# A change to a kernel

A Trainium2 kernel in Tile for eight cores. Each change is traced through the code before it is run; then its result is given, and at the end why.

## The inputs

From the reference program:

~~~python
D_MODEL = 2048
BATCH = 1
SEQ = 256
DEPTH = 1
D_CONV = 512
N_CONV_GROUPS = 4
D_ATT = 1024
N_HEADS = 8
HEAD_DIM = 128
D_CFM = 512
N_CFM_GROUPS = 4
D_MIX = D_CONV + D_ATT + D_CFM
D_IN = 3 * D_CONV + 3 * D_ATT + 2 * D_CFM
SHORT_CONV_W = 3
CFM_CONV_W = 31
MOBA_BLOCK = 256
MOBA_TOPK = 3
Q_CHUNK = 64
N_GROUPS = 4
EXPERTS_PER_GROUP = 8
N_EXPERTS = N_GROUPS * EXPERTS_PER_GROUP
TOPK_IN_GROUP = 2
D_EXPERT = 512
ROW_BLOCK = 128
EPS = 1e-6
NEG = -1e30
kernel_name = 'hymba_parallel_conv_moba_conformer_hmoe'
_drawn_inputs = setup_float32
def setup_float32(seed: int = 0) -> dict:
    key = jax.random.key(0)
    ks = jax.random.split(key, 20)
    L, D = DEPTH, D_MODEL
    def nrm(k, shape, scale):
        return jax.random.normal(k, shape, jnp.float32) * scale
    return {
        'x': nrm(ks[0], (BATCH, SEQ, D), 1.0),
        'norm1_g': 1.0 + nrm(ks[1], (L, D), 0.01),
        'w_in': nrm(ks[2], (L, D, D_IN), D ** -0.5),
        'conv_a_w': nrm(ks[3], (L, SHORT_CONV_W, D_CONV), SHORT_CONV_W ** -0.5),
        'conv_c_w': nrm(ks[4], (L, CFM_CONV_W, D_CFM), CFM_CONV_W ** -0.5),
        'conv_c_b': nrm(ks[5], (L, D_CFM), 0.01),
        'ln_c_g': 1.0 + nrm(ks[6], (L, D_CFM), 0.01),
        'ln_c_b': nrm(ks[7], (L, D_CFM), 0.01),
        'w_out': nrm(ks[8], (L, D_MIX, D), D_MIX ** -0.5),
        'norm2_g': 1.0 + nrm(ks[9], (L, D), 0.01),
        'router_g_w': nrm(ks[10], (L, D, N_GROUPS), D ** -0.5),
        'router_g_b': nrm(ks[11], (L, N_GROUPS), 0.01),
        'router_e_w': nrm(ks[12], (L, D, N_EXPERTS), D ** -0.5),
        'router_e_b': nrm(ks[13], (L, N_EXPERTS), 0.01),
        'w_gate': nrm(ks[14], (L, N_EXPERTS, D, D_EXPERT), D ** -0.5),
        'w_up': nrm(ks[15], (L, N_EXPERTS, D, D_EXPERT), D ** -0.5),
        'w_down': nrm(ks[16], (L, N_EXPERTS, D_EXPERT, D), D_EXPERT ** -0.5),
        'final_g': 1.0 + nrm(ks[17], (D,), 0.01),
    }
def setup_float32(seed=0):
    import zlib
    import numpy as np
    out = dict(_drawn_inputs(seed))
    spreads = {}
    factors = {'norm1_g': 2.909,
     'conv_c_b': 3.441,
     'ln_c_g': 14.004,
     'ln_c_b': 49.054,
     'norm2_g': 3.218,
     'router_g_b': 8.883,
     'router_e_b': 19.693,
     'final_g': 180.779}
    for name, (base, spread) in spreads.items():
        noise = np.random.default_rng([zlib.crc32(name.encode()), seed]).standard_normal(out[name].shape)
        drawn = base * np.exp(spread * noise) if base else spread * noise
        out[name] = __import__('jax').numpy.asarray(drawn.astype(out[name].dtype))
    for name, factor in factors.items():
        out[name] = (out[name] * factor).astype(out[name].dtype)
    return out
def setup_inputs():
    return {k: jnp.asarray(v).astype(jnp.bfloat16) for k, v in setup_float32(0).items()}
~~~

## The kernel

This version passes the check below. Parts that the changes do not touch are left out, as marked.

~~~python
import ml_dtypes
import numpy as np
import concourse.bass as bass
from concourse import mybir
BF = mybir.dt.bfloat16
F16 = mybir.dt.float16
F32 = mybir.dt.float32
ALU = mybir.AluOpType
ACTF = mybir.ActivationFunctionType
AX = mybir.AxisListType
AXES = ("core_a", "core_b", "hbm")
EPS = 1e-6
C = 64
NE = 4
def input_shard_spec():
    return {
        "conv_a_w": (None, None, AXES),
        "conv_c_w": (None, None, AXES),
        "conv_c_b": (None, AXES),
        "ln_c_g": (None, AXES),
        "ln_c_b": (None, AXES),
        "w_out": (None, None, AXES),
# ... lines 23 to 27 left out
    }
def _consts(nc):
    p = np.arange(128)
    ident = (p[:, None] == p[None, :]).astype(np.float32)
# ... lines 32 to 36 left out
    iota = np.broadcast_to(np.arange(C, dtype=np.float32), (128, C))
# ... lines 38 to 40 left out
    own = np.zeros((8, 128, 2, 32), np.float32)
# ... lines 42 to 45 left out
    own = own.reshape(8 * 128, 64).astype(ml_dtypes.bfloat16)
    slope = np.zeros((8, 128, 1), np.float32)
    for r in range(8):
        slope[r] = 2.0 ** (-(r + 1))
# ... lines 50 to 53 left out
        nc.inline_tensor(own, name="ktab_own"),
        nc.inline_tensor(slope.reshape(1024, 1), name="ktab_slope"),
    )
def kernel(tc, ins, outs):
    nc = tc.nc
    out = outs[0][0]
    tab_i, tab_b, tab_f, tab_own, tab_slope = _consts(nc)
    sy, act, dve, pool_e, pe = nc.sync, nc.scalar, nc.vector, nc.gpsimd, nc.tensor
    stream = []
    def load(out_ap, in_ap, depth=5):
        i = sy.dma_start(out=out_ap, in_=in_ap)
        if len(stream) >= depth:
            tc.add_manual_dep(
                i.ins,
                stream[-depth].ins.name,
                mybir.DependencyInfo(mybir.DependencyClass.Sync, mybir.DependencyReason.DATA),
                reason="stream depth",
            )
        stream.append(i)
# ... lines 73 to 75 left out
    ):
        st_lg = cst.tile([128, 2, 37], F32, name="lg")
        xn_all = cst.tile([128, 2, 8, 256], BF, name="xn_all")
        identb = cst.tile([128, 128], BF, name="identb")
        tabb = cst.tile([128, 128 + 64 + C], BF, name="tabb")
        tabf = cst.tile([128, 256], F32, name="tabf")
        own = cst.tile([128, 2, 32], BF, name="own")
        slope = cst.tile([128, 1], F32, name="slope")
        gT2 = cst.tile([128, 16], F32, name="gT2")
        rbias = cst.tile([128, 36], BF, name="rbias")
        tri, sel, iota = tabb[:, 0:128], tabb[:, 128:192], tabb[:, 192 : 192 + C]
        identf, grpf = tabf[:, 0:128], tabf[:, 128:256]
        gf = cst.tile([128, 512], BF, name="gf")
        onesb = cst.tile([128, 128], BF, name="onesb")
        onesf = cst.tile([128, 128], F32, name="onesf")
        act.dma_start(out=identb[:], in_=tab_i[:])
        x_sb = wp.tile([128, 2, 2048], BF, name="x_sb", tag="Xg0")
        xv = ins["x"][0].rearrange("(c p) d -> p c d", p=128)
        for q in range(4):
            load(x_sb[:, :, 512 * q : 512 * q + 512], xv[:, :, 512 * q : 512 * q + 512])
        pid_sp = sy.partition_id()
        pid_act = act.partition_id()
        pid_dve = dve.partition_id()
        pid_pool = pool_e.partition_id()
        epst = cst.tile([128, 1], F32, name="epst")
        act.preload_act_table_set("natural_log_exp_and_others")
        pool_e.memset(epst[:], EPS)
        pool_e.memset(onesb[:], 1.0)
        def rsqrt(dst, src, scale, part=slice(0, 128)):
            act.activation(dst, src, ACTF.Ln, bias=epst[part], scale=scale)
            act.activation(dst, dst, ACTF.Exp, scale=-0.5)
        pool_e.memset(onesf[:], 1.0)
        def load_expert(e, slot):
            gs = ins["w_gate"][0, e].rearrange("(p k) f -> p k f", p=128)
            us = ins["w_up"][0, e].rearrange("(p k) f -> p k f", p=128)
            ds_ = ins["w_down"][0, e].rearrange("(k p) f -> p k f", p=128)
            gt, dt_ = [], []
            for q in range(4):
                g = wp.tile([128, 4, 2, 512], BF, name="wgu", tag=f"{slot}g{q}")
                gt.append(g)
                for s in range(2):
                    k0 = 4 * q + 2 * s
                    load(g[:, 2 * s : 2 * s + 2, 0, :], gs[:, k0 : k0 + 2])
                    load(g[:, 2 * s : 2 * s + 2, 1, :], us[:, k0 : k0 + 2])
            for q in range(4):
                d = wp.tile([128, 4, 512], BF, name="wd", tag=f"{slot}d{q}")
                dt_.append(d)
                for s in range(2):
                    load(d[:, 2 * s : 2 * s + 2], ds_[:, 2 * s : 2 * s + 2, 512 * q : 512 * q + 512])
            return gt, dt_
        with tc.sbuf_pool(name="pa", bufs=1) as pa, tc.psum_pool(name="psa", bufs=8) as psp:
            def bank():
                return psp.tile([128, 512], F32, name="bk", tag="bk")
            def bankb():
                return psp.tile([128, 1024], BF, name="bkb", tag="bk")
            ln_src = pa.tile([1, 512], F32, name="ln_src")
            ln_dst = pa.tile([8, 512], F32, name="ln_dst")
            ac_src = pa.tile([128, 2, 256], BF, name="ac_src")
            ac_dst = pa.tile([128, 8, 2, 256], BF, name="ac_dst")
            yb_src = pa.tile([128, 256], F16, name="yb_src")
            yb_dst = pa.tile([128, 8, 256], F16, name="yb_dst")
            st_src = pa.tile([128, 2, 37], F32, name="st_src")
            st_dst = pa.tile([128, 8, 2, 37], F32, name="st_dst")
            xn_src = pa.tile([128, 2, 256], BF, name="xn_src")
# ... lines 140 to 146 left out
            gv = pa.tile([16, 128], BF, name="gv")
            act.dma_start(out=gv[:], in_=ins["norm1_g"][0].rearrange("(k p) -> k p", p=128))
            win = ins["w_in"][0].rearrange("(k p) c -> p k c", p=128)
            w12 = wp.tile([128, 16, 256], BF, name="w12", tag="Xg3")
            wq = wp.tile([128, 16, 128], BF, name="wq", tag="Xd0")
            wk = wp.tile([128, 16, 128], BF, name="wk", tag="Xd1")
            wv = wp.tile([128, 16, 128], BF, name="wv", tag="Xd2")
            wb = wp.tile([128, 16, 64], BF, name="wb", tag="Xd3")
            for dst, off, wid in (
                (w12[:, :, 0:64], 512, 64),
                (w12[:, :, 64:128], 4608, 64),
# ... lines 158 to 160 left out
                (wk[:], 2560, 128),
                (wv[:], 3584, 128),
                (wb[:], 0, 64),
            ):
                for h in range(2):
                    load(dst[:, 8 * h : 8 * h + 8], win[:, 8 * h : 8 * h + 8, bass.ds(pid_sp * wid + off, wid)])
            cw = pa.tile([31, 128], BF, name="cw")
            dve.memset(cw[:], 0.0)
            pool_e.dma_start(out=cw[28:31, 0:64], in_=ins["conv_a_w"][0])
            pool_e.dma_start(out=cw[:, 64:128], in_=ins["conv_c_w"][0])
            cvec = pa.tile([128, 3], BF, name="cvec")
            dve.memset(cvec[:], 0.0)
            for i, n in enumerate(("conv_c_b", "ln_c_g", "ln_c_b")):
                pool_e.dma_start(out=cvec[64:128, i : i + 1], in_=ins[n][0].rearrange("(p o) -> p o", o=1))
            act.dma_start(out=tabf[:], in_=tab_f[:])
            act.dma_start(out=tabb[:], in_=tab_b[:])
            act.dma_start(out=slope[:], in_=tab_slope[bass.ds(pid_act * 128, 128), :])
            for j in range(4):
                act.dma_start(out=gf[32 * j : 32 * j + 32], in_=ins["final_g"][512 * j : 512 * j + 512].rearrange("(o f) -> o f", o=1).to_broadcast([32, 512]))
            act.dma_start(out=own[:], in_=tab_own[bass.ds(pid_act * 128, 128), :].rearrange("p (c m) -> p c m", c=2))
            rw = pa.tile([128, 2, 36], BF, name="rw")
            pool_e.dma_start(out=rw[:, :, 0:4], in_=ins["router_g_w"][0].rearrange("(m p) e -> p m e", p=128))
            pool_e.dma_start(out=rw[:, :, 4:36], in_=ins["router_e_w"][0].rearrange("(m p) e -> p m e", p=128))
            pool_e.dma_start(out=rbias[:, 0:4], in_=ins["router_g_b"][0:1, :].to_broadcast([128, 4]))
            pool_e.dma_start(out=rbias[:, 4:36], in_=ins["router_e_b"][0:1, :].to_broadcast([128, 32]))
            g2l = pa.tile([128, 18], BF, name="g2l")
            pool_e.dma_start(
                out=g2l[:, 0:2],
                in_=ins["norm2_g"][0, bass.ds(pid_pool * 256, 256)].rearrange("(m p) -> p m", p=128),
            )
            pool_e.dma_start(out=g2l[:, 2:18], in_=ins["norm2_g"][0].rearrange("(p k) -> p k", p=128))
            gT = pa.tile([128, 16], F32, name="gT")
            cwT = pa.tile([128, 31], F32, name="cwT")
            cvf = pa.tile([128, 5], F32, name="cvf")
            R = pa.tile([128, 256], F32, name="R")
            hi = wp.tile([128, 16, 256], BF, name="hi", tag="Xg1")
            lo = wp.tile([128, 16, 256], BF, name="lo", tag="Xg2")
            scr = wp.tile([128, 2048], BF, name="scr", tag="Bd3")
            scr2 = wp.tile([128, 2048], BF, name="scr2", tag="Bd2")
            bias = pa.tile([128, 2, 256], F32, name="bias")
            g2f = pa.tile([128, 2], F32, name="g2f")
            rwg = pa.tile([128, 2, 36], F32, name="rwg")
            xl = pa.tile([128, 2, 256], BF, name="xl")
            wac = pa.tile([128, 8, 256], BF, name="wac")
            wyb = pa.tile([128, 8, 256], BF, name="wyb")
# ... lines 206 to 211 left out
            def fpa(name, w=256):
                return pa.tile([128, w], F32, name=name)
            ms = tc.manual_schedule(engines={mybir.EngineType.PE, mybir.EngineType.Activation, mybir.EngineType.DVE, mybir.EngineType.Pool})
            ms.__enter__()
            cbuf = wp.tile([128, 4, 256], F32, name="cbuf", tag="Bd1")
            zbuf = wp.tile([128, 1024], F32, name="zbuf", tag="Bd0")
            zp, dr = zbuf[:, 0:286], zbuf[:, 512:768]
            pT = pa.tile([128, 2, 256], F32, name="pT")
            pool_e.memset(zp[:, 0:30], 0.0)
            pool_e.memset(pT[:, 1, 0:128], 0.0)
            pool_e.tensor_copy(cvf[:, 0:3], cvec[:])
            pool_e.tensor_scalar(cvf[:, 3:5], cvec[:, 1:3], -1.0, None, ALU.mult)
            pool_e.iota(bias[:], [[-128, 2], [1, 256]], base=0, channel_multiplier=-1, allow_small_or_imprecise_dtypes=True)
            pool_e.tensor_scalar(bias[:], bias[:], slope[:], None, ALU.mult)
            pool_e.affine_select(
                out=bias[:], in_=bias[:], pattern=[[128, 2], [-1, 256]], compare_op=ALU.is_ge, fill=-1e30, base=0, channel_multiplier=1
            )
            pool_e.tensor_copy(g2f[:], g2l[:, 0:2])
            pool_e.tensor_copy(gT2[:], g2l[:, 2:18])
            for m in range(2):
                pool_e.tensor_scalar(rwg[:, m], rw[:, m], g2f[:, m : m + 1], None, ALU.mult)
            gps = bankb()
            pe.transpose(gps[:, 0:16], gv[:], identb[0:16, 0:16])
            dve.tensor_copy(gT[:], gps[:, 0:16])
            p1 = bank()
            def xpose(k):
                xt = bankb()
                for c in range(2):
                    pe.transpose(xt[:, c * 128 : c * 128 + 128], x_sb[:, c, 128 * k : 128 * k + 128], identb[:])
                act.activation(hi[:, k], xt[:, 0:256], ACTF.Copy, scale=gT[:, k : k + 1])
                dve.scalar_tensor_tensor(lo[:, k], xt[:, 0:256], gT[:, k : k + 1], hi[:, k], ALU.mult, ALU.subtract)
            def pstep(ps, w, k, mcols=128):
                pe.matmul(ps[0:mcols, 0:256], w[:, k], hi[:, k], start=(k == 0), stop=False)
                pe.matmul(ps[0:mcols, 0:256], w[:, k], lo[:, k], start=False, stop=(k == 15))
            LAG = 5
            for k in range(16 + LAG):
                if k < 16:
                    xpose(k)
                if k >= LAG:
                    pstep(p1, w12[:, :, 0:128], k - LAG)
            ss = pa.tile([128, 2], F32, name="ss")
            rstd = pa.tile([128, 2], F32, name="rstd")
            rstdq = pa.tile([128, 2], F32, name="rstdq")
            act.activation(scr[:], x_sb[:, 0], ACTF.Square, accum_out=ss[:, 0:1])
            dve.scalar_tensor_tensor(scr2[:], x_sb[:, 1], 1.0, x_sb[:, 1], ALU.mult, ALU.mult, accum_out=ss[:, 1:2])
            rsqrt(rstd[:], ss[:], 1.0 / 2048)
            for c in range(2):
                dve.tensor_scalar(dr[:, 128 * c : 128 * c + 128], identf, rstd[:, c : c + 1], None, ALU.mult)
            dve.tensor_scalar(rstdq[:], rstd[:], 128.0**-0.5, None, ALU.mult)
            p2 = bank()
            for k in range(12):
                pstep(p2, w12[:, :, 128:256], k)
            rps = bank()
            pe.matmul(rps[:, 0:256], onesf[:], dr, start=True, stop=True)
            act.copy(R[:], rps[:, 0:256])
            for k in range(12, 16):
                pstep(p2, w12[:, :, 128:256], k)
            cps = bankb()
            pe.transpose(cps[:, 0:31], cw[:], identb[0:31, 0:31])
            act.copy(cwT[:], cps[:, 0:31])
            t1, t2 = fpa("t1"), fpa("t2")
            dve.tensor_tensor(t1[:], p1[:, 0:256], R[:], ALU.mult)
            dve.tensor_tensor(t2[:], p2[:, 0:256], R[:], ALU.mult)
            hp = slice(64, 128)
            act.preload_act_table_set("sigmoid_and_others")
            act.activation(t2[hp], t2[hp], ACTF.Sigmoid)
            act.preload_act_table_set("natural_log_exp_and_others")
            dve.tensor_tensor(zp[:, 30:286], t1[:], t2[:], ALU.mult)
            zz = fpa("zz", 512)
            cv = zz[:, 0:256]
            cv2, cv3 = cbuf[:, 0], cbuf[:, 1]
            ND = 17
            dve.tensor_scalar(cv, zp[:, 30:286], cwT[:, 30:31], cvf[:, 0:1], ALU.mult, ALU.add)
            dve.tensor_scalar(cv2, zp[:, 29:285], cwT[:, 29:30], None, ALU.mult)
            for i, j in enumerate(range(28, 30 - ND, -1)):
                o = cv2 if i % 2 else cv
                dve.scalar_tensor_tensor(o, zp[:, j : j + 256], cwT[:, j : j + 1], o, ALU.mult, ALU.add)
            act.activation(cv3, zp[:, 0:256], ACTF.Copy, scale=cwT[:, 0:1])
            for j in range(1, 31 - ND):
                pr = cbuf[:, 2 + j % 2]
                act.activation(pr, zp[:, j : j + 256], ACTF.Copy, scale=cwT[:, j : j + 1])
                pool_e.tensor_tensor(cv3, cv3, pr, ALU.add)
            dve.tensor_tensor(cv, cv, cv2, ALU.add)
            dve.tensor_tensor(cv, cv, cv3, ALU.add)
            act.activation(zz[hp, 256:512], cv[hp], ACTF.Square)
            eB = load_expert(1, "B")
            pq = bank()
            for k in range(16):
                pstep(pq, wq, k)
            pk = bank()
            for k in range(16):
                pstep(pk, wk, k)
            qT, kT = fpa("qT"), fpa("kT")
            act.copy(qT[:], pq[:, 0:256])
            dve.tensor_tensor(kT[:], pk[:, 0:256], R[:], ALU.mult)
            lps = bank()
            pe.matmul(lps[0:1, :], onesf[hp, 0:1], zz[hp, :], start=True, stop=True)
            act.copy(ln_src[:], lps[0:1, :])
            n = cc.remote_dma_broadcast_einops(ln_dst[:], ln_src[:], remote_sem=s_ln, repeat="R p f -> S (R p) f")
            cc.wait_inc(s_ln, n, acquire=[ln_dst[:]])
            sm = pa.tile([128, 2, 256], F32, name="sm")
            mx = pa.tile([128, 2, 3], F32, name="mx")
            sc = [bank(), bank()]
            for c in range(2):
                wdt = 128 * (c + 1)
                pe.matmul(sc[c][:, 0:wdt], qT[:, 128 * c : 128 * c + 128], kT[:, 0:wdt], start=True, stop=True)
            for c in range(2):
                wdt = 128 * (c + 1)
                s = sm[:, c, 0:wdt]
                dve.scalar_tensor_tensor(s, sc[c][:, 0:wdt], rstdq[:, c : c + 1], bias[:, c, 0:wdt], ALU.mult, ALU.add)
                dve.tensor_reduce(mx[:, c, 0:1], s, AX.X, ALU.max, negate=True)
                act.activation(s, s, ACTF.Exp, bias=mx[:, c, 0:1], accum_out=mx[:, c, 1:2])
            for c in range(2):
                wdt = 128 * (c + 1)
                s = sm[:, c, 0:wdt]
                dve.reciprocal(mx[:, c, 2:3], mx[:, c, 1:2])
                dve.tensor_scalar(s, s, mx[:, c, 2:3], None, ALU.mult)
            v = pa.tile([128, 2, 128], F32, name="v")
            for c in range(2):
                pv = bank()
                for k in range(16):
                    pe.matmul(pv[:, 0:128], hi[:, k, 128 * c : 128 * c + 128], wv[:, k], start=(k == 0), stop=False)
                    pe.matmul(pv[:, 0:128], lo[:, k, 128 * c : 128 * c + 128], wv[:, k], start=False, stop=(k == 15))
                act.activation(v[:, c], pv[:, 0:128], ACTF.Copy, scale=rstd[:, c : c + 1])
            for c in range(2):
                for b in range(c + 1):
                    tp = bank()
                    pe.transpose(tp[:, 0:128], sm[:, c, 128 * b : 128 * b + 128], identf)
                    act.copy(pT[:, b, 128 * c : 128 * c + 128], tp[:, 0:128])
            p3 = bank()
            for k in range(8):
                pstep(p3, wb, k, 64)
            yps = bank()
            pe.matmul(yps[:, 0:256], v[:, 0], pT[:, 0], start=True, stop=False)
            pe.matmul(yps[:, 0:256], v[:, 1], pT[:, 1], start=False, stop=True)
            act.copy(yb_src[:], yps[:, 0:256])
            n = cc.remote_dma_broadcast_einops(yb_dst[:], yb_src[:], remote_sem=s_yb, repeat="R p f -> S p R f")
            cc.wait_inc(s_yb, n, acquire=[yb_dst[:]])
            for k in range(8, 16):
                pstep(p3, wb, k, 64)
            bg, yac = t1, t2
            lsum = bank()
            pe.matmul(lsum[:], onesf[0:8, :], ln_dst[:], start=True, stop=True)
            lw = fpa("lw", 512)
            var, zc = lw[hp, 0:256], lw[hp, 256:512]
            mean = zz[hp, 256:512]
            act.activation(mean, lsum[hp, 0:256], ACTF.Copy, scale=1.0 / 512)
            dve.tensor_tensor(var, mean, mean, ALU.mult)
            dve.scalar_tensor_tensor(var, lsum[hp, 256:512], 1.0 / 512, var, ALU.mult, ALU.subtract)
            dve.tensor_scalar(var, var, 0.0, None, ALU.max)
            dve.tensor_tensor(zc, cv[hp], mean, ALU.subtract)
            rsqrt(var, var, 1.0, hp)
            dve.tensor_tensor(zc, zc, var, ALU.mult)
            act.activation(var, zc, ACTF.Exp, scale=cvf[hp, 3:4], bias=cvf[hp, 4:5])
            dve.tensor_scalar(var, var, 1.0, None, ALU.add)
            dve.reciprocal(var, var)
            dve.tensor_scalar(zc, zc, cvf[hp, 1:2], cvf[hp, 2:3], ALU.mult, ALU.add)
            dve.tensor_tensor(bg[0:64], p3[0:64, 0:256], R[0:64], ALU.mult)
            dve.tensor_tensor(yac[0:64], bg[0:64], cv[0:64], ALU.mult)
            dve.tensor_tensor(yac[hp], zc, var, ALU.mult)
            act.copy(ac_src[:, 0], yac[:])
            dve.tensor_tensor(ac_src[:, 1], yac[:], ac_src[:, 0], ALU.subtract)
            n = cc.remote_dma_broadcast_einops(ac_dst[:], ac_src[:], remote_sem=s_ac, repeat="R p c f -> S p R c f")
            cc.wait_inc(s_ac, n, acquire=[ac_dst[:]])
            xnT = pa.tile([128, 2, 256], F32, name="xnT")
            dve.tensor_copy(xl[:], x_sb[:, :, bass.ds(pid_dve * 256, 256)])
            xps = [bank(), bank()]
            for m in range(2):
                for c in range(2):
                    pe.matmul(xps[m][:, 128 * c : 128 * c + 128], xl[:, c, 128 * m : 128 * m + 128], identb[:], start=(c == 0), stop=False, skip_group_check=True)
            for m in range(2):
                for r in range(8):
                    pe.matmul(xps[m][:, 0:256], wyb[:, r, 128 * m : 128 * m + 128], yb_dst[:, r], start=False, stop=False, skip_group_check=True)
            for m in range(2):
                for r in range(8):
                    for hl in range(2):
                        pe.matmul(xps[m][:, 0:256], wac[:, r, 128 * m : 128 * m + 128], ac_dst[:, r, hl], start=False, stop=(r == 7 and hl == 1), skip_group_check=True)
                if m == 0:
                    act.copy(xnT[:, m], xps[m][:, 0:256])
                else:
                    dve.tensor_copy(xnT[:, m, 0:128], xps[m][:, 0:128])
                    act.copy(xnT[:, m, 128:256], xps[m][:, 128:256])
# ... lines 394 to 414 left out
        ):
            def bank():
                return psp.tile([128, 512], F32, name="bk", tag="bk")
            def bankb():
                return psp.tile([128, 1024], BF, name="bkb", tag="bk")
            eX = load_expert(2, "X")
            eC = load_expert(3, "A")
            experts = [eA, eB, eX, eC]
            lg = st_lg
            rstd2 = pb.tile([128, 2], F32, name="rstd2")
            rsqrt(rstd2[:], lg[:, :, 36], 1.0 / 2048)
            for c in range(2):
                dve.scalar_tensor_tensor(lg[:, c, 0:36], lg[:, c, 0:36], rstd2[:, c : c + 1], rbias[:], ALU.mult, ALU.add)
            gm = pb.tile([128, 2, 1], F32, name="gm")
            dve.tensor_reduce(gm[:], lg[:, :, 0:4], AX.X, ALU.max)
            eg = pb.tile([128, 2, 4], F32, name="eg")
            dve.tensor_tensor(eg[:], lg[:, :, 0:4], gm[:].to_broadcast([128, 2, 4]), ALU.subtract)
            pen = pb.tile([128, 2, 4], F32, name="pen")
            dve.tensor_scalar(pen[:], eg[:], 0.0, -1e30, ALU.is_lt, ALU.mult)
            act.activation(eg[:], eg[:], ACTF.Exp)
            le = pb.tile([128, 2, 32], F32, name="le")
            mx8 = pb.tile([128, 2, 8], F32, name="mx8")
            for c in range(2):
                dve.tensor_tensor(
                    le[:, c].rearrange("p (g e) -> p g e", g=4),
                    lg[:, c, 4:36].rearrange("p (g e) -> p g e", g=4),
                    pen[:, c, :, None].to_broadcast([128, 4, 8]),
                    ALU.add,
                )
                dve.max(mx8[:, c], le[:, c])
            lel = pb.tile([128, 2, NE], F32, name="lel")
            dve.tensor_copy(lel[:], le[:, :, bass.ds(pid_dve * NE, NE)])
            m1 = pb.tile([128, 2, NE], F32, name="m1")
            m2 = pb.tile([128, 2, NE], F32, name="m2")
            A = pb.tile([128, 2, NE], F32, name="A")
            Ab = pb.tile([128, 2, NE], BF, name="Ab")
            G = pb.tile([128, 2, NE], F32, name="G")
            bc = [128, 2, NE]
            dve.tensor_tensor(m1[:], lel[:], mx8[:, :, 0:1].to_broadcast(bc), ALU.is_equal)
            dve.tensor_tensor(m2[:], lel[:], mx8[:, :, 1:2].to_broadcast(bc), ALU.is_equal)
            dve.tensor_tensor(m2[:], m2[:], m1[:], ALU.is_gt)
            dve.tensor_tensor(Ab[:], m1[:], m2[:], ALU.add)
            dve.tensor_tensor(A[:], m1[:], m2[:], ALU.add)
            pp = bank()
            pe.matmul(pp[:, 0:NE], tri, Ab[:, 0], start=True, stop=True)
            pe.matmul(pp[:, NE : 2 * NE], onesb[:], Ab[:, 0], start=True, stop=False)
            pe.matmul(pp[:, NE : 2 * NE], tri, Ab[:, 1], start=False, stop=True)
            pos = pb.tile([128, 2, NE], F32, name="pos")
            dve.scalar_tensor_tensor(
                pos[:].rearrange("p c e -> p (c e)"), pp[:, 0 : 2 * NE], 1.0, A[:].rearrange("p c e -> p (c e)"), ALU.add, ALU.mult
            )
            dve.tensor_scalar(pos[:], pos[:], -1.0, None, ALU.add)
            P = pb.tile([128, 2, NE, C], BF, name="P")
            GPd = pb.tile([128, 2, NE, 2, C], BF, name="GPd")
            for c in range(2):
                for e in range(NE):
                    (pool_e if c else dve).tensor_scalar(P[:, c, e], iota, pos[:, c, e : e + 1], rstd2[:, c : c + 1], ALU.is_equal, ALU.mult)
            pg = pb.tile([128, 2, 1], F32, name="pg")
            dve.tensor_reduce(pg[:], eg[:], AX.X, ALU.add)
            e2 = pb.tile([128, 2, 1], F32, name="e2")
            dve.tensor_tensor(e2[:], mx8[:, :, 1:2], mx8[:, :, 0:1], ALU.subtract)
            act.activation(e2[:], e2[:], ACTF.Exp)
            gg = pb.tile([128, 2, 2], F32, name="gg")
            dve.scalar_tensor_tensor(gg[:, :, 0:1], e2[:], 1.0, pg[:], ALU.add, ALU.mult)
            dve.reciprocal(gg[:, :, 0:1], gg[:, :, 0:1])
            dve.tensor_tensor(gg[:, :, 1:2], gg[:, :, 0:1], e2[:], ALU.mult)
            dve.tensor_tensor(m1[:], m1[:], gg[:, :, 0:1].to_broadcast(bc), ALU.mult)
            dve.tensor_tensor(m2[:], m2[:], gg[:, :, 1:2].to_broadcast(bc), ALU.mult)
            dve.tensor_tensor(G[:], m1[:], m2[:], ALU.add)
            h2T = pb.tile([128, 16, NE, C], BF, name="h2T")
            xnf = xn_all[:].rearrange("p c r f -> p c (r f)")
            for k in range(16):
                hp_ = bank()
                for c in range(2):
                    pe.matmul(hp_[:, 0 : NE * C], xnf[:, c, bass.DynSlice(k, 128, step=16)], P[:, c].rearrange("p e s -> p (e s)"), start=(c == 0), stop=(c == 1))
# ... lines 490 to 497 left out
            gpt = pb.tile([128, NE, 256], BF, name="gpt")
# ... lines 499 to 503 left out
            y_sb = pb.tile([128, NE, 4, 256], BF, name="y_sb")
            def gate_up(e):
# ... lines 506 to 516 left out
                sg = pb.tile([128, 256], F32, name="sg")
                sl = act.activation(sg[:], gu[:, 0:256], ACTF.Silu)
                if e == 3:
                    ld = act.preload_act_table_set("natural_log_exp_and_others")
                    tc.add_manual_dep(
                        ld.ins, sl.ins.name, mybir.DependencyInfo(mybir.DependencyClass.NoSync, mybir.DependencyReason.DATA), reason="table order"
                    )
                hb = pb.tile([128, 256], BF, name="hb")
# ... lines 525 to 528 left out
                hT = pb.tile([128, 2, 2, C], BF, name="hT")
                dve.tensor_copy(hT[:].rearrange("p a b s -> p (a b s)"), ht[:, 0:256])
                return hT
            def down(e, q, hT, dst, i, width=256):
                _, wdt_ = experts[e]
                yp = bank()
                for f in range(4):
                    h, fi = f // 2, f % 2
                    for dh in range(2):
                        pe.matmul(yp[64 * dh : 64 * dh + 64, 0:256], hT[:, fi, h], wdt_[q][:, f, 256 * dh : 256 * dh + 256], start=(f == 0), stop=(f == 3))
                if i % 2:
                    act.copy(dst, yp[:, 0:256])
                else:
                    dve.tensor_copy(dst, yp[:, 0:256])
# ... lines 543 to 546 left out
            rs_dst = wp.tile([128, 4, 2, 512], BF, name="rs_dst", tag="Bg0")
            rs_src = wp.tile([128, 4, 2, 512], BF, name="rs_src", tag="Bg1")
            fall = wp.tile([128, 8, 512], BF, name="fall", tag="Bg2")
            fo = pb.tile([128, 512], BF, name="fo")
            def scatter(q, banks, es, last):
                for e in es:
                    for c in range(2):
# ... lines 554 to 567 left out
            ) as cc:
                fin = psf.tile([128, 512], F32, name="fin")
# ... lines 570 to 594 left out
                f1 = pb.tile([128, 1], F32, name="f1")
                fs = bank()
                act.activation(fs[:], fin[:], ACTF.Square, accum_out=f1[:])
                fg = pb.tile([128, 512], F32, name="fg")
# ... lines 599 to 601 left out
                r3 = pb.tile([128, 1], F32, name="r3")
# ... lines 603 to 613 left out
~~~

## The check

Each version is built for the chip and then run in the instruction-level simulator with its race detector on. The run must end, and the outputs must be finite and agree with the reference within bounds. A version can fail by a data race, a semaphore race, a deadlock, NaN or inf, wrong values, a read of memory that it has not written, or a refusal by the build. The simulator fills memory that was never written with NaN and refuses most reads of bytes that still belong to an earlier tile. Tile gives a tile its slot at its first write; tiles of one tag take their slots in the order in which the code first writes them, while other ready work may be reordered; a deadlock over slots is found when the kernel is built. The race detector takes semaphore waits and drains, with what follows from them, as order. Queue order serves between TensorE's matmuls and transposes, except in the row-tile case below; on another engine it does not order a compute instruction's write after an earlier compute instruction's read, whatever the distance. It also counts as data races, when nothing orders them, two engines on one PSUM bank and 32-partition quadrant, reads included; two matmuls from different row tiles of one tiling mode into one bank and quadrant; and two Pool instructions in which different Q7 cores both read or both write the same 16 partitions, the cores being counted from each operand's start partition. A wait on an engine's compute instruction covers its earlier compute instructions. Most reads of SBUF or PSUM bytes last written under another tensor's name are refused, padding included.

## Change 1, to the kernel above

~~~diff
--- before.py
+++ after.py
@@ -94,7 +94,6 @@
         for q in range(4):
             load(x_sb[:, :, 512 * q : 512 * q + 512], xv[:, :, 512 * q : 512 * q + 512])
         pid_sp = sy.partition_id()
-        pid_act = act.partition_id()
         pid_dve = dve.partition_id()
         pid_pool = pool_e.partition_id()
         epst = cst.tile([128, 1], F32, name="epst")
@@ -162,6 +161,14 @@
                 (wv[:], 3584, 128),
                 (wb[:], 0, 64),
             ):
+                if off == 1536:
+                    sy.dma_start(out=tabf[:], in_=tab_f[:])
+                    sy.dma_start(out=slope[:], in_=tab_slope[bass.ds(pid_sp * 128, 128), :])
+                if off == 3584:
+                    sy.dma_start(out=tabb[:], in_=tab_b[:])
+                    sy.dma_start(out=own[:], in_=tab_own[bass.ds(pid_sp * 128, 128), :].rearrange("p (c m) -> p c m", c=2))
+                    for j in range(4):
+                        sy.dma_start(out=gf[32 * j : 32 * j + 32], in_=ins["final_g"][512 * j : 512 * j + 512].rearrange("(o f) -> o f", o=1).to_broadcast([32, 512]))
                 for h in range(2):
                     load(dst[:, 8 * h : 8 * h + 8], win[:, 8 * h : 8 * h + 8, bass.ds(pid_sp * wid + off, wid)])
             cw = pa.tile([31, 128], BF, name="cw")
@@ -172,12 +179,6 @@
             dve.memset(cvec[:], 0.0)
             for i, n in enumerate(("conv_c_b", "ln_c_g", "ln_c_b")):
                 pool_e.dma_start(out=cvec[64:128, i : i + 1], in_=ins[n][0].rearrange("(p o) -> p o", o=1))
-            act.dma_start(out=tabf[:], in_=tab_f[:])
-            act.dma_start(out=tabb[:], in_=tab_b[:])
-            act.dma_start(out=slope[:], in_=tab_slope[bass.ds(pid_act * 128, 128), :])
-            for j in range(4):
-                act.dma_start(out=gf[32 * j : 32 * j + 32], in_=ins["final_g"][512 * j : 512 * j + 512].rearrange("(o f) -> o f", o=1).to_broadcast([32, 512]))
-            act.dma_start(out=own[:], in_=tab_own[bass.ds(pid_act * 128, 128), :].rearrange("p (c m) -> p c m", c=2))
             rw = pa.tile([128, 2, 36], BF, name="rw")
             pool_e.dma_start(out=rw[:, :, 0:4], in_=ins["router_g_w"][0].rearrange("(m p) e -> p m e", p=128))
             pool_e.dma_start(out=rw[:, :, 4:36], in_=ins["router_e_w"][0].rearrange("(m p) e -> p m e", p=128))
@@ -221,15 +222,15 @@
             pool_e.memset(pT[:, 1, 0:128], 0.0)
             pool_e.tensor_copy(cvf[:, 0:3], cvec[:])
             pool_e.tensor_scalar(cvf[:, 3:5], cvec[:, 1:3], -1.0, None, ALU.mult)
+            pool_e.tensor_copy(g2f[:], g2l[:, 0:2])
+            pool_e.tensor_copy(gT2[:], g2l[:, 2:18])
+            for m in range(2):
+                pool_e.tensor_scalar(rwg[:, m], rw[:, m], g2f[:, m : m + 1], None, ALU.mult)
             pool_e.iota(bias[:], [[-128, 2], [1, 256]], base=0, channel_multiplier=-1, allow_small_or_imprecise_dtypes=True)
             pool_e.tensor_scalar(bias[:], bias[:], slope[:], None, ALU.mult)
             pool_e.affine_select(
                 out=bias[:], in_=bias[:], pattern=[[128, 2], [-1, 256]], compare_op=ALU.is_ge, fill=-1e30, base=0, channel_multiplier=1
             )
-            pool_e.tensor_copy(g2f[:], g2l[:, 0:2])
-            pool_e.tensor_copy(gT2[:], g2l[:, 2:18])
-            for m in range(2):
-                pool_e.tensor_scalar(rwg[:, m], rw[:, m], g2f[:, m : m + 1], None, ALU.mult)
             gps = bankb()
             pe.transpose(gps[:, 0:16], gv[:], identb[0:16, 0:16])
             dve.tensor_copy(gT[:], gps[:, 0:16])
@@ -258,6 +259,7 @@
             for c in range(2):
                 dve.tensor_scalar(dr[:, 128 * c : 128 * c + 128], identf, rstd[:, c : c + 1], None, ALU.mult)
             dve.tensor_scalar(rstdq[:], rstd[:], 128.0**-0.5, None, ALU.mult)
+            dve.tensor_copy(xl[:], x_sb[:, :, bass.ds(pid_dve * 256, 256)])
             p2 = bank()
             for k in range(12):
                 pstep(p2, w12[:, :, 128:256], k)
@@ -277,24 +279,6 @@
             act.activation(t2[hp], t2[hp], ACTF.Sigmoid)
             act.preload_act_table_set("natural_log_exp_and_others")
             dve.tensor_tensor(zp[:, 30:286], t1[:], t2[:], ALU.mult)
-            zz = fpa("zz", 512)
-            cv = zz[:, 0:256]
-            cv2, cv3 = cbuf[:, 0], cbuf[:, 1]
-            ND = 17
-            dve.tensor_scalar(cv, zp[:, 30:286], cwT[:, 30:31], cvf[:, 0:1], ALU.mult, ALU.add)
-            dve.tensor_scalar(cv2, zp[:, 29:285], cwT[:, 29:30], None, ALU.mult)
-            for i, j in enumerate(range(28, 30 - ND, -1)):
-                o = cv2 if i % 2 else cv
-                dve.scalar_tensor_tensor(o, zp[:, j : j + 256], cwT[:, j : j + 1], o, ALU.mult, ALU.add)
-            act.activation(cv3, zp[:, 0:256], ACTF.Copy, scale=cwT[:, 0:1])
-            for j in range(1, 31 - ND):
-                pr = cbuf[:, 2 + j % 2]
-                act.activation(pr, zp[:, j : j + 256], ACTF.Copy, scale=cwT[:, j : j + 1])
-                pool_e.tensor_tensor(cv3, cv3, pr, ALU.add)
-            dve.tensor_tensor(cv, cv, cv2, ALU.add)
-            dve.tensor_tensor(cv, cv, cv3, ALU.add)
-            act.activation(zz[hp, 256:512], cv[hp], ACTF.Square)
-            eB = load_expert(1, "B")
             pq = bank()
             for k in range(16):
                 pstep(pq, wq, k)
@@ -302,19 +286,48 @@
             for k in range(16):
                 pstep(pk, wk, k)
             qT, kT = fpa("qT"), fpa("kT")
-            act.copy(qT[:], pq[:, 0:256])
-            dve.tensor_tensor(kT[:], pk[:, 0:256], R[:], ALU.mult)
+            v = pa.tile([128, 2, 128], F32, name="v")
+            sc = [bank(), bank()]
+            def value(c):
+                pv = bank()
+                for k in range(16):
+                    pe.matmul(pv[:, 0:128], hi[:, k, 128 * c : 128 * c + 128], wv[:, k], start=(k == 0), stop=False)
+                    pe.matmul(pv[:, 0:128], lo[:, k, 128 * c : 128 * c + 128], wv[:, k], start=False, stop=(k == 15))
+                return pv
+            zz = fpa("zz", 512)
+            cv = zz[:, 0:256]
+            cv2, cv3 = cbuf[:, 0], cbuf[:, 1]
+            sm = pa.tile([128, 2, 256], F32, name="sm")
+            mx = pa.tile([128, 2, 3], F32, name="mx")
+            ND = 21
+            act.activation(cv3, zp[:, 0:256], ACTF.Copy, scale=cwT[:, 0:1])
+            for j in range(1, 31 - ND):
+                pr = cbuf[:, 2 + j % 2]
+                act.activation(pr, zp[:, j : j + 256], ACTF.Copy, scale=cwT[:, j : j + 1])
+                pool_e.tensor_tensor(cv3, cv3, pr, ALU.add)
+                if j == 3:
+                    act.copy(qT[:], pq[:, 0:256])
+            dve.tensor_scalar(cv, zp[:, 30:286], cwT[:, 30:31], cvf[:, 0:1], ALU.mult, ALU.add)
+            dve.tensor_scalar(cv2, zp[:, 29:285], cwT[:, 29:30], None, ALU.mult)
+            for i, j in enumerate(range(28, 30 - ND, -1)):
+                o = cv2 if i % 2 else cv
+                dve.scalar_tensor_tensor(o, zp[:, j : j + 256], cwT[:, j : j + 1], o, ALU.mult, ALU.add)
+                if i == 12:
+                    dve.tensor_tensor(kT[:], pk[:, 0:256], R[:], ALU.mult)
+            dve.tensor_tensor(cv, cv, cv2, ALU.add)
+            dve.tensor_tensor(cv, cv, cv3, ALU.add)
+            act.activation(zz[hp, 256:512], cv[hp], ACTF.Square)
+            eB = load_expert(1, "B")
+            pv = [value(0)]
+            for c in range(2):
+                wdt = 128 * (c + 1)
+                pe.matmul(sc[c][:, 0:wdt], qT[:, 128 * c : 128 * c + 128], kT[:, 0:wdt], start=True, stop=True)
+            pv.append(value(1))
             lps = bank()
             pe.matmul(lps[0:1, :], onesf[hp, 0:1], zz[hp, :], start=True, stop=True)
             act.copy(ln_src[:], lps[0:1, :])
             n = cc.remote_dma_broadcast_einops(ln_dst[:], ln_src[:], remote_sem=s_ln, repeat="R p f -> S (R p) f")
             cc.wait_inc(s_ln, n, acquire=[ln_dst[:]])
-            sm = pa.tile([128, 2, 256], F32, name="sm")
-            mx = pa.tile([128, 2, 3], F32, name="mx")
-            sc = [bank(), bank()]
-            for c in range(2):
-                wdt = 128 * (c + 1)
-                pe.matmul(sc[c][:, 0:wdt], qT[:, 128 * c : 128 * c + 128], kT[:, 0:wdt], start=True, stop=True)
             for c in range(2):
                 wdt = 128 * (c + 1)
                 s = sm[:, c, 0:wdt]
@@ -322,24 +335,21 @@
                 dve.tensor_reduce(mx[:, c, 0:1], s, AX.X, ALU.max, negate=True)
                 act.activation(s, s, ACTF.Exp, bias=mx[:, c, 0:1], accum_out=mx[:, c, 1:2])
             for c in range(2):
+                act.activation(v[:, c], pv[c][:, 0:128], ACTF.Copy, scale=rstd[:, c : c + 1])
+            for c in range(2):
                 wdt = 128 * (c + 1)
                 s = sm[:, c, 0:wdt]
                 dve.reciprocal(mx[:, c, 2:3], mx[:, c, 1:2])
                 dve.tensor_scalar(s, s, mx[:, c, 2:3], None, ALU.mult)
-            v = pa.tile([128, 2, 128], F32, name="v")
-            for c in range(2):
-                pv = bank()
-                for k in range(16):
-                    pe.matmul(pv[:, 0:128], hi[:, k, 128 * c : 128 * c + 128], wv[:, k], start=(k == 0), stop=False)
-                    pe.matmul(pv[:, 0:128], lo[:, k, 128 * c : 128 * c + 128], wv[:, k], start=False, stop=(k == 15))
-                act.activation(v[:, c], pv[:, 0:128], ACTF.Copy, scale=rstd[:, c : c + 1])
+            p3 = bank()
+            for k in range(10):
+                pstep(p3, wb, k, 64)
             for c in range(2):
                 for b in range(c + 1):
                     tp = bank()
                     pe.transpose(tp[:, 0:128], sm[:, c, 128 * b : 128 * b + 128], identf)
                     act.copy(pT[:, b, 128 * c : 128 * c + 128], tp[:, 0:128])
-            p3 = bank()
-            for k in range(8):
+            for k in range(10, 13):
                 pstep(p3, wb, k, 64)
             yps = bank()
             pe.matmul(yps[:, 0:256], v[:, 0], pT[:, 0], start=True, stop=False)
@@ -347,9 +357,18 @@
             act.copy(yb_src[:], yps[:, 0:256])
             n = cc.remote_dma_broadcast_einops(yb_dst[:], yb_src[:], remote_sem=s_yb, repeat="R p f -> S p R f")
             cc.wait_inc(s_yb, n, acquire=[yb_dst[:]])
-            for k in range(8, 16):
+            for k in range(13, 16):
                 pstep(p3, wb, k, 64)
             bg, yac = t1, t2
+            lo64 = slice(0, 64)
+            dve.tensor_tensor(bg[lo64], p3[lo64, 0:256], R[lo64], ALU.mult)
+            dve.tensor_tensor(yac[lo64], bg[lo64], cv[lo64], ALU.mult)
+            act.copy(ac_src[lo64, 0], yac[lo64])
+            dve.tensor_tensor(ac_src[lo64, 1], yac[lo64], ac_src[lo64, 0], ALU.subtract)
+            xps = [bank(), bank()]
+            for m in range(2):
+                for c in range(2):
+                    pe.matmul(xps[m][:, 128 * c : 128 * c + 128], xl[:, c, 128 * m : 128 * m + 128], identb[:], start=(c == 0), stop=False, skip_group_check=True)
             lsum = bank()
             pe.matmul(lsum[:], onesf[0:8, :], ln_dst[:], start=True, stop=True)
             lw = fpa("lw", 512)
@@ -362,23 +381,14 @@
             dve.tensor_tensor(zc, cv[hp], mean, ALU.subtract)
             rsqrt(var, var, 1.0, hp)
             dve.tensor_tensor(zc, zc, var, ALU.mult)
-            act.activation(var, zc, ACTF.Exp, scale=cvf[hp, 3:4], bias=cvf[hp, 4:5])
-            dve.tensor_scalar(var, var, 1.0, None, ALU.add)
-            dve.reciprocal(var, var)
-            dve.tensor_scalar(zc, zc, cvf[hp, 1:2], cvf[hp, 2:3], ALU.mult, ALU.add)
-            dve.tensor_tensor(bg[0:64], p3[0:64, 0:256], R[0:64], ALU.mult)
-            dve.tensor_tensor(yac[0:64], bg[0:64], cv[0:64], ALU.mult)
-            dve.tensor_tensor(yac[hp], zc, var, ALU.mult)
-            act.copy(ac_src[:, 0], yac[:])
-            dve.tensor_tensor(ac_src[:, 1], yac[:], ac_src[:, 0], ALU.subtract)
+            act.preload_act_table_set("silu_and_others")
+            act.activation(yac[hp], zc, ACTF.Silu, scale=cvf[hp, 1:2], bias=cvf[hp, 2:3])
+            act.preload_act_table_set("natural_log_exp_and_others")
+            act.copy(ac_src[hp, 0], yac[hp])
+            dve.tensor_tensor(ac_src[hp, 1], yac[hp], ac_src[hp, 0], ALU.subtract)
             n = cc.remote_dma_broadcast_einops(ac_dst[:], ac_src[:], remote_sem=s_ac, repeat="R p c f -> S p R c f")
             cc.wait_inc(s_ac, n, acquire=[ac_dst[:]])
             xnT = pa.tile([128, 2, 256], F32, name="xnT")
-            dve.tensor_copy(xl[:], x_sb[:, :, bass.ds(pid_dve * 256, 256)])
-            xps = [bank(), bank()]
-            for m in range(2):
-                for c in range(2):
-                    pe.matmul(xps[m][:, 128 * c : 128 * c + 128], xl[:, c, 128 * m : 128 * m + 128], identb[:], start=(c == 0), stop=False, skip_group_check=True)
             for m in range(2):
                 for r in range(8):
                     pe.matmul(xps[m][:, 0:256], wyb[:, r, 128 * m : 128 * m + 128], yb_dst[:, r], start=False, stop=False, skip_group_check=True)
@@ -421,19 +431,19 @@
             eC = load_expert(3, "A")
             experts = [eA, eB, eX, eC]
             lg = st_lg
-            rstd2 = pb.tile([128, 2], F32, name="rstd2")
+            rstd2 = cst.tile([128, 2], F32, name="rstd2")
             rsqrt(rstd2[:], lg[:, :, 36], 1.0 / 2048)
             for c in range(2):
                 dve.scalar_tensor_tensor(lg[:, c, 0:36], lg[:, c, 0:36], rstd2[:, c : c + 1], rbias[:], ALU.mult, ALU.add)
-            gm = pb.tile([128, 2, 1], F32, name="gm")
+            gm = cst.tile([128, 2, 1], F32, name="gm")
             dve.tensor_reduce(gm[:], lg[:, :, 0:4], AX.X, ALU.max)
-            eg = pb.tile([128, 2, 4], F32, name="eg")
+            eg = cst.tile([128, 2, 4], F32, name="eg")
             dve.tensor_tensor(eg[:], lg[:, :, 0:4], gm[:].to_broadcast([128, 2, 4]), ALU.subtract)
-            pen = pb.tile([128, 2, 4], F32, name="pen")
+            pen = cst.tile([128, 2, 4], F32, name="pen")
             dve.tensor_scalar(pen[:], eg[:], 0.0, -1e30, ALU.is_lt, ALU.mult)
             act.activation(eg[:], eg[:], ACTF.Exp)
-            le = pb.tile([128, 2, 32], F32, name="le")
-            mx8 = pb.tile([128, 2, 8], F32, name="mx8")
+            le = cst.tile([128, 2, 32], F32, name="le")
+            mx8 = cst.tile([128, 2, 8], F32, name="mx8")
             for c in range(2):
                 dve.tensor_tensor(
                     le[:, c].rearrange("p (g e) -> p g e", g=4),
@@ -442,13 +452,13 @@
                     ALU.add,
                 )
                 dve.max(mx8[:, c], le[:, c])
-            lel = pb.tile([128, 2, NE], F32, name="lel")
+            lel = cst.tile([128, 2, NE], F32, name="lel")
             dve.tensor_copy(lel[:], le[:, :, bass.ds(pid_dve * NE, NE)])
-            m1 = pb.tile([128, 2, NE], F32, name="m1")
-            m2 = pb.tile([128, 2, NE], F32, name="m2")
-            A = pb.tile([128, 2, NE], F32, name="A")
-            Ab = pb.tile([128, 2, NE], BF, name="Ab")
-            G = pb.tile([128, 2, NE], F32, name="G")
+            m1 = cst.tile([128, 2, NE], F32, name="m1")
+            m2 = cst.tile([128, 2, NE], F32, name="m2")
+            A = cst.tile([128, 2, NE], F32, name="A")
+            Ab = cst.tile([128, 2, NE], BF, name="Ab")
+            G = cst.tile([128, 2, NE], F32, name="G")
             bc = [128, 2, NE]
             dve.tensor_tensor(m1[:], lel[:], mx8[:, :, 0:1].to_broadcast(bc), ALU.is_equal)
             dve.tensor_tensor(m2[:], lel[:], mx8[:, :, 1:2].to_broadcast(bc), ALU.is_equal)
@@ -459,7 +469,7 @@
             pe.matmul(pp[:, 0:NE], tri, Ab[:, 0], start=True, stop=True)
             pe.matmul(pp[:, NE : 2 * NE], onesb[:], Ab[:, 0], start=True, stop=False)
             pe.matmul(pp[:, NE : 2 * NE], tri, Ab[:, 1], start=False, stop=True)
-            pos = pb.tile([128, 2, NE], F32, name="pos")
+            pos = cst.tile([128, 2, NE], F32, name="pos")
             dve.scalar_tensor_tensor(
                 pos[:].rearrange("p c e -> p (c e)"), pp[:, 0 : 2 * NE], 1.0, A[:].rearrange("p c e -> p (c e)"), ALU.add, ALU.mult
             )
@@ -468,13 +478,13 @@
             GPd = pb.tile([128, 2, NE, 2, C], BF, name="GPd")
             for c in range(2):
                 for e in range(NE):
-                    (pool_e if c else dve).tensor_scalar(P[:, c, e], iota, pos[:, c, e : e + 1], rstd2[:, c : c + 1], ALU.is_equal, ALU.mult)
-            pg = pb.tile([128, 2, 1], F32, name="pg")
+                    (pool_e if c and e > 1 else dve).tensor_scalar(P[:, c, e], iota, pos[:, c, e : e + 1], rstd2[:, c : c + 1], ALU.is_equal, ALU.mult)
+            pg = cst.tile([128, 2, 1], F32, name="pg")
             dve.tensor_reduce(pg[:], eg[:], AX.X, ALU.add)
-            e2 = pb.tile([128, 2, 1], F32, name="e2")
+            e2 = cst.tile([128, 2, 1], F32, name="e2")
             dve.tensor_tensor(e2[:], mx8[:, :, 1:2], mx8[:, :, 0:1], ALU.subtract)
             act.activation(e2[:], e2[:], ACTF.Exp)
-            gg = pb.tile([128, 2, 2], F32, name="gg")
+            gg = cst.tile([128, 2, 2], F32, name="gg")
             dve.scalar_tensor_tensor(gg[:, :, 0:1], e2[:], 1.0, pg[:], ALU.add, ALU.mult)
             dve.reciprocal(gg[:, :, 0:1], gg[:, :, 0:1])
             dve.tensor_tensor(gg[:, :, 1:2], gg[:, :, 0:1], e2[:], ALU.mult)
~~~

### Trace

1. Hunks in order.
   - `pid_act` is removed.
   - `tabf`, `slope`, `tabb`, `own` and `gf` move from `act` queue DMAs to `sy` DMAs inside the weight loop, keyed on `off == 1536` and `off == 3584`, with `pid_sp` indices.
   - The Pool copies `g2f`, `gT2`, `rwg` move ahead of the `bias` chain.
   - The `xl` copy moves up behind `rstdq`.
   - The convolution moves behind the `pq` and `pk` matmuls, with `ND` going from 17 to 21.
   - `value(c)` and the score matmuls move ahead of `lps` (tag `bk`, 8 banks); the `v` copies move behind the Exps.
   - `p3` is split 10/3/3.
   - The low half of `yac`/`ac_src` and the `xps` identity matmuls move ahead of `lsum`.
   - Exp plus reciprocal becomes `ACTF.Silu` with two table preloads.
   - Sixteen routing tiles go from `pb` to `cst`.
   - `P` goes to Pool only for `c and e > 1`.

2. Table DMAs: does each guard fire exactly once? `off == 3584` is the printed `(wv[:], 3584, 128)`. The 1536 entry lies in lines 158 to 160, left out. `D_IN` puts the gated convolution in columns 0 to 1535, q at 1536, k at 2560, v at 3584. Since `wq` is printed as a tile, read by `pstep(pq, wq, k)`, and needs 128 columns from 1536, one of the three hidden entries carries that offset; the other two fit `w12[:, :, 128:256]`. So `tabf` and `slope` get written once. Their first readers, `identf` in the `dr` product and `slope[:]` in the Pool multiply, come later in the code on the same tile names, so Tile supplies the waits. `pid_sp * 128` indexes the 1024-row tables like the old one. No other printed line uses `pid_act`.

3. Could the extra `sy` DMAs block the loads? They wait on no compute, because the `cst` tiles are fresh, and they are not in `stream`, so the depth-5 chain keeps its members. The inner loop's `j` touches nothing outside itself.

4. Pool order: `g2f` is written before the `rwg` multiply, and `cvec`, `g2l`, `rw` arrive by earlier DMAs. All operands start at partition 0, so each Q7 core keeps its own 16 partitions.

5. Convolution taps. DVE: 30, 29, then `range(28, 9, -1)`, which is 28 to 10: first i=0 j=28 on `cv`, i=12 j=16 (where `kT` is made), last i=18 j=10. ScalarE: tap 0, then j=1 to 9, with `qT` copied at j=3. That is 21 + 10 = 31 taps, none twice. `pr` alternates slots 3, 2, 3 of `cbuf`, and the rewrite at j=3 waits for Pool's read of j=1 through Tile. `cv3` is complete before `dve.tensor_tensor(cv, cv, cv3, ALU.add)`.

6. Is there a slot cycle among the banks? First writes run: gps 1, xt0–5 2–7, p1 8, xt6–15 9–18, p2 19, rps 20, cps 21, pq 22, pk 23, pv0 24, sc0 25, sc1 26, pv1 27, lps 28, p3 29, tp 30–32, yps 33, xps 34–35, lsum 36. In the tightest stretch pv0, sc0, sc1, pv1, lps, p3, tp0, tp1 make eight. tp2 then needs one freed. ScalarE's order is the `ln_src` copy, both Exps, both `v` copies, then the `pT` copies; the scores are read by DVE before those Exps. None of these before the `pT` copies depends on tp2, so pv0 is already on its way to release. Earlier, sc0 needs an older bank: p1, p2, rps, cps are read by instructions that need neither scores nor `kT`. Later lsum can take lps's bank after `act.copy(ln_src[:], lps[0:1, :])`. The row-64 matmul into lps and the row-0 matmul into lsum are then ordered through that copy.

7. Does a cross-engine wait loop appear? PE stops before sc0 for `qT` (ScalarE at j=3) and `kT` (DVE at i=12). Those need `zp`, `cwT`, pq and pk, all earlier on PE. `lps` needs the finished convolution, which needs no scores. Each core sends `ln_src` before its `wait_inc`, and nothing before that send waits for a peer's data, so the remote order holds on all eight cores.

8. `eB` claims Bd0 and Bd1 from `zbuf` and `cbuf`. The last readers are the taps and the two adds; `load_expert(1, "B")` is written after both, so no accessor of the old tiles follows it.

9. `xl`: `x_sb` has been loaded and the tile keeps its `pa` name; the identity matmuls come later. In `xps`, c=0 has `start=True` and c=1 does not. The Trainium skill's PSUM page says the first clears the bits over the whole bank and later writes overwrite where bits are clear, so columns 128–255 are set, then r=0 adds. The interposed `lsum` is in another bank, since `xps` stays live.

10. Half tiles: `yac[lo64]` is `t2`, last read by the `zp` product. `ac_src` gets halves 0–63 and 64–127 for both c before the broadcast. All paired SBUF inputs (`yac` and `ac_src`, `bg` and `cv`) start in the same quadrant, so the VectorE hang clause is untouched. `p3` gathers k=0–9, 10–12, 13–15, with start at 0 and stop at 15.

11. Silu: the old result was (g·zc+b)/(1+exp(−g·zc−b)), with columns 1 and 2 of `cvf` as g and b. `scale=cvf[hp, 1:2], bias=cvf[hp, 2:3]` gives the same argument. The Trainium skill's ScalarE page warns that a function missing from the active set returns garbage. Here the preload precedes it under the manual schedule, and the exp/log set is restored afterwards. Whether the builder knows the name `silu_and_others` is not printed; `ACTF.Silu` itself is already used at `sl`.

12. Space, in bytes per partition with 32-byte padding. `wp`: 3 × (4×8192 + 4×4096) = 147456. Printed `cst`: 12448. Printed `pa`: 50720. Sum 210624 against about 212,800 usable. The routing tiles add 14×32 + 256 + 64 = 768, making 211392 with about 1,400 to spare. Tiles in lines left out (140–146, 206–211, 394–414) are uncounted, so a refusal cannot be excluded, but nothing printed exceeds the limit.

13. Routing tiles: each new `cst` name is distinct from the printed ones, and each is written before it is read in unchanged order. `P` is still covered: c=0 all four and c=1 e=0,1 on DVE, e=2,3 on Pool, all in SBUF. `_consts`, `gate_up`, `scatter` are partly hidden but not altered.

14. Weighing: no printed line gives a race, a cycle or a wrong value. The riskiest new access is tp2's bank beside the early pv and sc banks, closed by the `ln_src` copy, DVE's score reads and the `v` copies, none of which waits for tp2. The remaining doubt is the margin of about 1,400 bytes against hidden tiles. A pass is expected, with a space refusal as the alternative.

Verdict before the run: it passes the check (chance of passing: 83 in 100).

### Result

The version passed the check.

## Why change 1 passed

A near version read memory that it had not written, or went out of bounds:

~~~text
concourse.bass_interp.WorkerFailure: Worker process crashed during simulation: 1 (exit code 1), 2 (exit code 1), 3 (exit code 1), 4 (exit code 1), 5 (exit code 1), 6 (exit code 1), 7 (exit code 1), 8 (exit code 1)
Worker 1 raised RuntimeError: Attempt to read data for sbuf tensor qT_503 (id: 69) accessed memory that's uninitialized
(The other workers' errors are in this exception's `raised`, and on stderr.)
~~~

From that version to this one:

~~~diff
--- before.py
+++ after.py
@@ -295,9 +295,4 @@
                     pe.matmul(pv[:, 0:128], lo[:, k, 128 * c : 128 * c + 128], wv[:, k], start=False, stop=(k == 15))
                 return pv
-            pv = [value(0)]
-            for c in range(2):
-                wdt = 128 * (c + 1)
-                pe.matmul(sc[c][:, 0:wdt], qT[:, 128 * c : 128 * c + 128], kT[:, 0:wdt], start=True, stop=True)
-            pv.append(value(1))
             zz = fpa("zz", 512)
             cv = zz[:, 0:256]
@@ -324,4 +319,9 @@
             act.activation(zz[hp, 256:512], cv[hp], ACTF.Square)
             eB = load_expert(1, "B")
+            pv = [value(0)]
+            for c in range(2):
+                wdt = 128 * (c + 1)
+                pe.matmul(sc[c][:, 0:wdt], qT[:, 128 * c : 128 * c + 128], kT[:, 0:wdt], start=True, stop=True)
+            pv.append(value(1))
             lps = bank()
             pe.matmul(lps[0:1, :], onesf[hp, 0:1], zz[hp, :], start=True, stop=True)
~~~

The place most easily broken is the moved score matmul, which reads two tiles whose writers moved as well. In this version `act.copy(qT[:], pq[:, 0:256])` runs inside the ScalarE tap loop at `j == 3`, and `dve.tensor_tensor(kT[:], pk[:, 0:256], R[:], ALU.mult)` inside the DVE loop at `i == 12`. Both loops stand in the code before `pv = [value(0)]` and the two matmuls on `qT` and `kT`, so each read has an earlier recorded writer and Tile puts a wait on it.

The near version differs only in that the block from `pv = [value(0)]` to `pv.append(value(1))` stood above `zz = fpa("zz", 512)`, ahead of both loops. There the score matmul is traced before any write of `qT`; the later copy cannot be its source, and the read meets bytes never written. The message says this by name: `sbuf tensor qT_503` "accessed memory that's uninitialized". `kT` had the same fault there, likely hidden because `qT` stopped the run first.

The deciding rule comes from the code order and the message: a tile's read depends on writes traced before it, never on later ones.

On a chip. No chip run of this version is shown, and a pass in the simulator leaves that open.

The trace in hindsight. The forecast was right. Step 7 decided it: it places the `qT` and `kT` writers ahead of sc0, though it argues about a wait loop rather than about an unwritten read. Step 6's numbering holds: `LAG = 5` lets `pstep` run first at k = 5, after `xpose(5)`, so p1 is the eighth first write. Its "lsum can take lps's bank" names only a possibility, and whichever tile takes that bank next waits for the copy out of lps. Step 2 inferred the 1536 entry from left-out lines, and step 12 could not count hidden tiles; the pass settles both, the space doubt and the name `silu_and_others` in step 11.

To carry over. When a change moves matmuls and the copies that fill their operands past each other, check for each operand tile that its first write still stands in the code before its first read.
